# A change to a kernel

A Trainium2 kernel in Tile. Each change is traced through the code before it is run; then its result is given, and at the end why.

## The inputs

From the reference program:

~~~python
D_MODEL = 1024
BATCH = 1
SEQ = 512
DEPTH = 1
N_META = 16
EPS = 1e-6
ATT_HEADS = 8
ATT_HEAD_DIM = 64
ATT_WIDTH = ATT_HEADS * ATT_HEAD_DIM
Q_BLOCK = 128
HGRN_HEADS = 8
HGRN_K = 128
HGRN_V = 128
HGRN_KEY_WIDTH = HGRN_HEADS * HGRN_K
HGRN_WIDTH = HGRN_HEADS * HGRN_V
HGRN_CHUNK = 64
N_GROUPS = 4
EXPERTS_PER_GROUP = 8
N_EXPERTS = N_GROUPS * EXPERTS_PER_GROUP
TOP_K = 2
EXPERT_FF = 512
MOE_BLOCK = 128
IN_SIZES = (ATT_WIDTH, ATT_WIDTH, ATT_WIDTH, ATT_HEADS, HGRN_KEY_WIDTH, HGRN_KEY_WIDTH, HGRN_WIDTH, HGRN_WIDTH, D_MODEL, D_MODEL)
IN_WIDTH = sum(IN_SIZES)
kernel_name = 'hybrid_fox_hgrn2_hier_moe_block'
_drawn_inputs = setup_inputs
def setup_inputs(seed: int = 0) -> dict:
    key = jax.random.key(seed)
    ks = jax.random.split(key, 18)
    n = jax.random.normal
    f32 = jnp.float32
    return {
        'x': n(ks[0], (BATCH, SEQ, D_MODEL), f32),
        'meta_tokens': n(ks[1], (N_META, D_MODEL), f32),
        'norm_mix_w': 1.0 + 0.02 * n(ks[2], (DEPTH, D_MODEL), f32),
        'w_in': n(ks[3], (DEPTH, D_MODEL, IN_WIDTH), f32) * D_MODEL ** -0.5,
        'attn_forget_b': 3.0 + 0.5 * n(ks[4], (DEPTH, ATT_HEADS), f32),
        'hgrn_lb_logits': 0.1 * n(ks[5], (DEPTH + 1, HGRN_KEY_WIDTH), f32),
        'hgrn_norm_w': 1.0 + 0.02 * n(ks[6], (DEPTH, HGRN_V), f32),
        'w_attn_out': n(ks[7], (DEPTH, ATT_WIDTH, D_MODEL), f32) * ATT_WIDTH ** -0.5,
        'w_hgrn_out': n(ks[8], (DEPTH, HGRN_WIDTH, D_MODEL), f32) * HGRN_WIDTH ** -0.5,
        'w_o': n(ks[9], (DEPTH, D_MODEL, D_MODEL), f32) * D_MODEL ** -0.5,
        'norm_ffn_w': 1.0 + 0.02 * n(ks[10], (DEPTH, D_MODEL), f32),
        'w_router_group': n(ks[11], (DEPTH, D_MODEL, N_GROUPS), f32) * D_MODEL ** -0.5,
        'b_router_group': 0.01 * n(ks[12], (DEPTH, N_GROUPS), f32),
        'w_router_expert': n(ks[13], (DEPTH, D_MODEL, N_EXPERTS), f32) * D_MODEL ** -0.5,
        'b_router_expert': 0.01 * n(ks[14], (DEPTH, N_EXPERTS), f32),
        'w_expert_in': n(ks[15], (DEPTH, N_EXPERTS, D_MODEL, 2 * EXPERT_FF), f32) * D_MODEL ** -0.5,
        'w_expert_out': n(ks[16], (DEPTH, N_EXPERTS, EXPERT_FF, D_MODEL), f32) * EXPERT_FF ** -0.5,
        'norm_final_w': 1.0 + 0.02 * n(ks[17], (D_MODEL,), f32),
    }
def setup_inputs(seed=0):
    import zlib
    import numpy as np
    out = dict(_drawn_inputs(seed))
    spreads = {}
    factors = {'norm_mix_w': 2.969,
     'hgrn_norm_w': 16.431,
     'b_router_group': 26.597,
     'b_router_expert': 27.175,
     'norm_final_w': 8.239,
     'norm_ffn_w': 5.762}
    for name, (base, spread) in spreads.items():
        noise = np.random.default_rng([zlib.crc32(name.encode()), seed]).standard_normal(out[name].shape)
        drawn = base * np.exp(spread * noise) if base else spread * noise
        out[name] = jnp.asarray(drawn.astype(out[name].dtype))
    for name, factor in factors.items():
        out[name] = (out[name] * factor).astype(out[name].dtype)
    return out
~~~

## The kernel

This version passes the check below. Parts that the changes do not touch are left out, as marked.

~~~python
from contextlib import ExitStack
import numpy as np
import concourse.bass as bass
import concourse.tile as tile
from concourse import mybir
F32 = mybir.dt.float32
F32R = mybir.dt.float32r
BF16 = mybir.dt.bfloat16
I32 = mybir.dt.int32
U32 = mybir.dt.uint32
AF = mybir.ActivationFunctionType
ALU = mybir.AluOpType
AX = mybir.AxisListType
PSUM = bass.MemoryType.PSUM
M = 16
S = 512
L = M + S
D = 1024
KD = D // 128
NB = S // 128
EPS = 1e-6
NEG = -1.0e30
FAR = float(np.exp(25.0))
SLOT = 4 * L
SLOTS = 13
STREAM = 5
PIECES = 18
NP = 16
RING = 12
AHEAD = 2
class Stage:
    def __init__(self):
        self.side = []
    def add(self, gen):
        self.side.append(gen)
    def step(self, n=1):
        for _ in range(n):
            if not self.side:
                return
            try:
                next(self.side[0])
            except StopIteration:
                self.side.pop(0)
    def drain(self):
        while self.side:
            self.step()
def hybrid_block(tc, I, out, dbg=None):
    nc = tc.nc
    V, A, G, T = nc.vector, nc.scalar, nc.gpsimd, nc.tensor
    ctx = ExitStack()
    with ctx:
        sb = ctx.enter_context(tc.tile_pool(name="sb", bufs=1))
        ps = ctx.enter_context(tc.tile_pool(name="ps", bufs=1, space=PSUM))
        ctx.enter_context(tc.manual_schedule(engines={mybir.EngineType.SP}))
        def st(shape, dt=F32, tag=None, bufs=1, name=None):
            return sb.tile(shape, dt, tag=tag or name, bufs=bufs, name=name or tag)
        def slot(name, n=4, dt=F32, w=None, stream=False):
            t_ = sb.tile([128, SLOT], dt, tag="stream" if stream else "slot", bufs=STREAM if stream else SLOTS, name=name)
            w = w or {4: L, 2: 1024, 1: 2048}[n]
            return t_[:, :n * w].rearrange("p (n w) -> p n w", n=n)
        def piece(name, dt=F32, w=L):
            return sb.tile([128, L], dt, tag="piece", bufs=PIECES, name=name)[:, :w]
        def bank(name, main=False):
            return ps.tile([128, 512], F32, tag="main" if main else "side", bufs=4, name=name)
        ident = st([128, 128], name="ident")
        io = piece("io", F32, 128)
        G.iota(io, pattern=[[1, 128]], base=0, channel_multiplier=-1, allow_small_or_imprecise_dtypes=True)
        V.tensor_scalar(ident, io, 0.0, None, op0=ALU.is_equal)
        identb = st([128, 128], BF16, name="identb")
        V.tensor_copy(identb, ident)
        before = st([128, 128], BF16, name="before")
        V.tensor_scalar(before, io, 0.0, None, op0=ALU.is_gt)
        onesb = st([128, 128], BF16, name="onesb")
        V.memset(onesb, 1.0)
        causal = st([128, 128], BF16, name="causal")
        V.tensor_scalar(causal, io, 0.0, NEG, op0=ALU.is_gt, op1=ALU.mult)
# ... lines 77 to 106 left out
        sel = st([128, 8, 128], BF16, name="sel")
# ... lines 108 to 138 left out
        def rms(src, n, scr):
            ss = st([128, 4], tag="ss", bufs=4, name="ss")
            A.activation(scr[0], src[:, :512], AF.Square, accum_out=ss[:n, 0:1])
            V.scalar_tensor_tensor(scr[1], src[:, 512:], 1.0, src[:, 512:], op0=ALU.mult, op1=ALU.mult,
                                   accum_out=ss[:n, 1:2])
            V.tensor_tensor(ss[:n, 2:3], ss[:n, 0:1], ss[:n, 1:2], op=ALU.add)
            V.tensor_scalar(ss[:n, 2:3], ss[:n, 2:3], 1.0 / D, EPS, op0=ALU.mult, op1=ALU.add)
            G.tensor_tensor(ss[:n, 3:4], ss[:n, 2:3], mhalf[:n, 0:1], op=ALU.pow)
            return ss[:n, 3:4]
        for b in [-1] + list(range(NB)):
            n, src, c0 = (M, xm, 0) if b < 0 else (128, x[b], M + 128 * b)
            y = slot("y", 2)[:, 0]
            r = rms(src, n, [y[:n, :512], y[:n, 512:]])
            V.scalar_tensor_tensor(y[:n], src, r, nmw[:n], op0=ALU.mult, op1=ALU.mult)
            for i in range(2):
                pv = bank("pu").rearrange("p (k t) -> p k t", t=128)
                for k in range(4):
                    T.transpose(pv[:, k, :n], y[:n, 512 * i + 128 * k:512 * i + 128 * k + 128], ident[:n, :n])
                a, b_ = uh[i][:, :, c0:c0 + n], ul[i][:, :, c0:c0 + n]
                A.activation(a, pv[:, :, :n], AF.Copy)
                V.tensor_tensor(b_, pv[:, :, :n], a.bitcast(F32), op=ALU.subtract)
        stage = Stage()
        state = {"n": 0}
        loads, tiles, made = [], [], {}
        def want(src, cols, parts):
            for o in parts:
                tiles.append((len(loads), o, min(parts[1] if len(parts) > 1 else cols, cols - o)))
            loads.append((src, cols))
        want(I["w_fa"], 1024, [0])
# ... lines 168 to 184 left out
        def fetch(i):
            if i < len(loads) and ("l", i) not in made:
                w = slot("w", 1, stream=True)[:, 0]
                nc.sync.dma_start(w[:, :loads[i][1]], loads[i][0])
                made["l", i] = w
        def cut(i):
            if i >= len(tiles) or ("s", i) in made:
                return
            li, o, c = tiles[i]
            fetch(li)
            w = made["l", li][:, o:o + c]
            ws = slot("ws", 2, F32R, stream=True)
            wh, wl = ws[:, 0, :c], ws[:, 1, :c]
            A.activation(wh, w, AF.Copy)
            V.tensor_tensor(wl, w, wh.bitcast(F32), op=ALU.subtract)
            made["s", i] = wh.rearrange("p (k c) -> p k c", c=128), wl.rearrange("p (k c) -> p k c", c=128)
        def weights():
            i = state["n"]
            state["n"] += 1
            fetch(tiles[i][0])
            cut(i)
            if i + 1 < len(tiles):
                for j in range(AHEAD + 1):
                    fetch(tiles[i + 1][0] + j)
                cut(i + 1)
            return made.pop(("s", i))
        def mm3(p, wh, wl, mh, ml, nk):
            for k in range(nk):
                for j, (a, m) in enumerate(((wh, mh), (wh, ml), (wl, mh))):
                    for i, pp in enumerate(p):
                        T.matmul(pp, a[:, k], m(k, i), start=(k == 0 and j == 0), stop=(k == nk - 1 and j == 2))
                stage.step()
        def proj(full):
            wh, wl = weights()
            if full:
                p = [bank("pj", True), bank("pk", True)]
                mm3([a[:, 0:264] for a in p], wh, wl, lambda k, i: uh[k // 4][:, k % 4, 264 * i:264 * i + 264],
                    lambda k, i: ul[k // 4][:, k % 4, 264 * i:264 * i + 264], KD)
                return [a[:, 0:264] for a in p]
            p = bank("pj", True)
            mm3([p], wh, wl, lambda k, i: uh[k // 4][:, k % 4, M:], lambda k, i: ul[k // 4][:, k % 4, M:], KD)
            return p
        def logistic(dst, src, floor=False):
            o = 0
            for p in src:
                A.activation(dst[:, o:o + p.shape[-1]], p, AF.Exp, scale=-1.0)
                o += p.shape[-1]
            if floor:
                V.tensor_scalar(dst, dst, FAR, None, op0=ALU.min)
            A.activation(dst, dst, AF.Ln, bias=1.0)
            A.activation(dst, dst, AF.Exp, scale=-1.0)
        def both(f, dst, src):
            for i in range(2):
                f(dst[:, 264 * i:264 * i + 264], src[i])
        pf = proj(True)
        fz = slot("fz")
        z, az, cf, t2 = (fz[:96, j] for j in range(4))
        both(lambda o, i_: V.tensor_scalar(o, i_[:96], fcol[:96], None, op0=ALU.add), z, pf)
        V.scalar_tensor_tensor(az, z, -1.0, z, op0=ALU.mult, op1=ALU.min)
        A.activation(az, az, AF.Exp)
        A.activation(az, az, AF.Ln, bias=1.0)
        V.scalar_tensor_tensor(z, z, 0.0, az, op0=ALU.min, op1=ALU.subtract)
        V.tensor_tensor_scan(cf, zero1[:96].to_broadcast([96, L]), z, 0.0, op0=ALU.add, op1=ALU.add)
        cb = st([128, L], BF16, name="cb")
        V.memset(cb, 0.0)
        V.tensor_copy(cb[0:96], cf)
        V.tensor_tensor(t2, cf, cb[0:96], op=ALU.subtract)
        V.tensor_copy(cb[32:64], t2[32:64])
        V.tensor_copy(cb[64:96], t2[64:96])
        V.tensor_tensor(t2[64:96], t2[64:96], cb[64:96], op=ALU.subtract)
        V.tensor_copy(cb[64:96], t2[64:96])
        if dbg:
            nc.sync.dma_start(dbg["c"], cf[0:8])
        lb = st([128, 4, 8], name="lb")
        V.tensor_tensor(lb[:, 2], lbl[:, 0], lbl[:, 1], op=ALU.max)
        for r in range(2):
            V.tensor_tensor(lb[:, r], lbl[:, r], lb[:, 2], op=ALU.subtract)
            A.activation(lb[:, r], lb[:, r], AF.Exp)
        V.tensor_tensor(lb[:, 2], lb[:, 0], lb[:, 1], op=ALU.add)
        V.reciprocal(lb[:, 3], lb[:, 2])
        V.tensor_tensor(lb[:, 0], lb[:, 0], lb[:, 3], op=ALU.mult)
        V.tensor_scalar(lb[:, 1], lb[:, 0], -1.0, 1.0, op0=ALU.mult, op1=ALU.add)
        ohT_h = [slot(f"ohh{i}", 4, F32R, S) for i in range(2)]
        ohT_l = [slot(f"ohl{i}", 4, F32R, S) for i in range(2)]
        sT = [st([128, NB, 128], tag="sT", bufs=2, name=f"sT{i}") for i in range(2)]
        sD = [st([128, NB, 32], tag="sD", bufs=2, name=f"sD{i}") for i in range(2)]
        for i in range(2):
            V.memset(sT[i], 0.0)
            V.memset(sD[i], 0.0)
        LEV = (64, 32, 16, 8, 4)
        def hgrn(h, f, b, q, v, g, kd, qe):
            br = b[:, M:]
            def by(ap, w):
                return ap.rearrange("p (c t) -> p c t", t=w)
            ea, eb = slot("ea", 4, F32, S), slot("eb", 4, F32, S)
            fs = slot("fs", 4, F32, S)
            lev = [ea[:, 0], ea[:, 1], ea[:, 2], ea[:, 3], fs[:, 0]]
            qdg, kdg = eb[:, 0], eb[:, 2]
            vt, ss = (by(fs[:, j], 128) for j in (2, 3))
            pv = bank("pv")
            for c in range(NB):
                T.transpose(pv[:, 128 * c:128 * c + 128], v[:, M + 128 * c:M + 128 * c + 128], ident)
            A.activation(vt.rearrange("p c t -> p (c t)"), pv, AF.Copy)
            V.tensor_tensor(by(eb[:, 1], 128), by(br, 128)[:, :, 127:128].to_broadcast([128, 4, 128]), by(br, 128),
                            op=ALU.subtract)
            A.activation(eb[:, 1], eb[:, 1], AF.Exp)
            em = st([128, M], tag="em", bufs=2, name="em")
            A.activation(em, b[:, 0:M], AF.Exp, scale=-1.0, bias=b[:, M - 1:M])
            yield
            def levels(js):
                for j in js:
                    w = LEV[j]
                    n = S // (2 * w)
                    e, bb = by(lev[j], 2 * w), by(br, 2 * w)
                    an = bb[:, :, w - 1:w].to_broadcast([128, n, w])
                    V.tensor_tensor(e[:, :, :w], an, bb[:, :, :w], op=ALU.subtract)
                    V.tensor_tensor(e[:, :, w:], bb[:, :, w:], an, op=ALU.subtract)
            kr = f[:, M:]
            levels((0,))
            V.tensor_tensor(kd[:, M:], kr, eb[:, 1], op=ALU.mult)
            V.tensor_tensor(kd[:, 0:M], f[:, 0:M], em, op=ALU.mult)
            yield
            levels((1,))
            A.activation(ea[:, 0:2], ea[:, 0:2], AF.Exp)
            yield
            pk = bank("pk")
            for c in range(NB - 1):
                T.transpose(pk[:, 128 * c:128 * c + 128], kd[:, M + 128 * c:M + 128 * c + 128], ident)
            kt = st([128, NB - 1, 128], tag="kt", bufs=1, name="kt")
            V.tensor_copy(kt.rearrange("p c t -> p (c t)"), pk[:, :384])
            yield
            pm = bank("pm")
            T.transpose(pm[:M, 0:128], v[:, 0:M], ident)
            T.transpose(pm[:M, 128:256], kd[:, 0:M], ident)
            mt = st([M, 256], tag="mt", bufs=1, name="mt")
            V.tensor_copy(mt, pm[:M, :256])
            A.activation(eb[:, 3], br, AF.Exp)
            yield
            levels((2, 3))
            A.activation(ea[:, 2:4], ea[:, 2:4], AF.Exp)
            yield
            pi = bank("pi")
            T.matmul(pi[:, 0:128], mt[:, 128:256], mt[:, 0:128], start=True, stop=True)
            for c in range(NB - 1):
                T.matmul(pi[:, 128 * c + 128:128 * c + 256], kt[:, c], vt[:, c], start=True, stop=True)
            A.activation(ss[:, 0], pi[:, 0:128], AF.Copy)
            yield
            levels((4,))
            V.tensor_tensor(by(eb[:, 0], 4), by(br, 4), by(br, 4)[:, :, 1:2].to_broadcast([128, 128, 4]), op=ALU.subtract)
            A.activation(fs[:, 0], fs[:, 0], AF.Exp)
            A.activation(eb[:, 2], eb[:, 0], AF.Exp, scale=-1.0)
            A.activation(eb[:, 0], eb[:, 0], AF.Exp)
            yield
            for c in range(NB - 1):
                V.scalar_tensor_tensor(ss[:, c + 1], ss[:, c], eb[:, 3, 128 * c + 127:128 * c + 128],
                                       pi[:, 128 * c + 128:128 * c + 256], op0=ALU.mult, op1=ALU.add)
            yield
            yield
            for j, w in enumerate(LEV):
                e = by(lev[j], 2 * w)
                V.tensor_tensor(e[:, :, :w], e[:, :, :w], by(kr, 2 * w)[:, :, :w], op=ALU.mult)
                V.tensor_tensor(e[:, :, w:], e[:, :, w:], by(q, 2 * w)[:, :, w:], op=ALU.mult)
                yield
            V.tensor_tensor(kdg, kr, eb[:, 2], op=ALU.mult)
            V.tensor_tensor(qdg, q, eb[:, 0], op=ALU.mult)
            yield
            V.tensor_tensor(qe, q, eb[:, 3], op=ALU.mult)
            yield
            yield
            pc, pd = bank("pc"), bank("pd")
            p4, d4 = by(pc, 128), by(pd, 128)
            l64, l32, l16, l8, l4 = lev
            for c in range(NB):
                o = 128 * c
                T.matmul(p4[0:64, c, 64:128], l64[:, o:o + 64], l64[:, o + 64:o + 128], start=True, stop=True)
                for j in range(2):
                    r = slice(64 * j, 64 * j + 32)
                    T.matmul(p4[r, c, 64 * j + 32:64 * j + 64], l32[:, o + 64 * j:o + 64 * j + 32],
                             l32[:, o + 64 * j + 32:o + 64 * j + 64], start=True, stop=True)
                for j in range(4):
                    r, o = slice(32 * j, 32 * j + 32), 128 * c + 32 * j
                    T.matmul(d4[r, c, 0:32], kdg[:, o:o + 32], qdg[:, o:o + 32], start=True, stop=True)
                    for z_, (l, w) in enumerate(((l4, 4), (l8, 8), (l16, 16))):
                        T.matmul(d4[r, c, 32 + 16 * z_:48 + 16 * z_], l[:, o:o + 32],
                                 by(l[:, o:o + 32], 2 * w)[:, :, w:], start=True, stop=True)
                yield
            sc, sd = sT[h % 2], sD[h % 2]
            V.copy_predicated(sd, m4c, d4[:, :, 0:32])
            for z_, w in enumerate((4, 8, 16)):
                V.copy_predicated(sd.rearrange("p c (a t) -> p c a t", t=2 * w)[:, :, :, w:],
                                  mx_[w].rearrange("p c (a t) -> p c a t", t=w),
                                  d4[:, :, 32 + 16 * z_:48 + 16 * z_].rearrange("p c (a t) -> p c a t", t=w))
            A.activation(sc[0:64, :, 64:128], p4[0:64, :, 64:128], AF.Copy)
            A.activation(sc[0:32, :, 32:64], p4[0:32, :, 32:64], AF.Copy)
            A.activation(sc[64:96, :, 96:128], p4[64:96, :, 96:128], AF.Copy)
            for j in range(4):
                r = slice(32 * j, 32 * j + 32)
                if j % 2:
                    A.activation(sc[r, :, r], sd[r], AF.Copy)
                else:
                    V.tensor_copy(sc[r, :, r], sd[r])
            for _ in range(4):
                yield
            po = bank("po")
            for c in range(NB):
                T.matmul(po[:, 128 * c:128 * c + 128], sc[:, c], vt[:, c], start=True, stop=False)
                T.matmul(po[:, 128 * c:128 * c + 128], qe[:, 128 * c:128 * c + 128], ss[:, c], start=False, stop=True)
            sq, on = eb[:, 1], eb[:, 2]
            A.activation(sq, po, AF.Square)
            rs = st([128, 3, 4], tag="rs", bufs=2, name="rs")
            V.tensor_reduce(rs[:, 0], sq.rearrange("p (c t) -> p c t", t=128), axis=AX.X, op=ALU.add)
            V.tensor_scalar(rs[:, 1], rs[:, 0], 1.0 / 128, EPS, op0=ALU.mult, op1=ALU.add)
            G.tensor_tensor(rs[:, 2], rs[:, 1], mhalf[:, 0:4], op=ALU.pow)
            V.tensor_tensor(on.rearrange("p (c t) -> p c t", t=128), po.rearrange("p (c t) -> p c t", t=128),
                            rs[:, 2, :, None].to_broadcast([128, 4, 128]), op=ALU.mult)
            for _ in range(4):
                yield
            oo = eb[:, 0]
            pt = bank("pt")
            for c in range(NB):
                T.transpose(pt[:, 128 * c:128 * c + 128], on[:, 128 * c:128 * c + 128], ident)
            V.scalar_tensor_tensor(oo, pt, hnw, g, op0=ALU.mult, op1=ALU.mult)
            A.activation(ohT_h[h // 4][:, h % 4], oo, AF.Copy)
            V.tensor_tensor(ohT_l[h // 4][:, h % 4], oo, ohT_h[h // 4][:, h % 4].bitcast(F32), op=ALU.subtract)
            yield
        for h in range(8):
            pf = proj(True)
            f, v, b, lf, kd = (piece(n_) for n_ in ("f", "v", "b", "lf", "kd"))
            q, g, qe = (piece(n_, F32, S) for n_ in ("q", "g", "qe"))
            logistic(f, pf, True)
            pi = proj(True)
            both(lambda o, i_: A.activation(o, i_, AF.Copy), v, pi)
            V.tensor_scalar(f, f, lb[:, 1, h:h + 1], lb[:, 0, h:h + 1], op0=ALU.mult, op1=ALU.add)
            A.activation(lf, f, AF.Ln)
            V.tensor_tensor_scan(b, reset, lf, 0.0, op0=ALU.mult, op1=ALU.add)
            V.tensor_scalar(f, f, -1.0, 1.0, op0=ALU.mult, op1=ALU.add)
            pq = proj(False)
            A.activation(q, pq, AF.Copy, scale=128 ** -0.5)
            pg = proj(False)
            logistic(g, [pg])
            stage.add(hgrn(h, f, b, q, v, g, kd, qe))
        mix = [slot(f"mix{i}", 4, F32, S) for i in range(2)]
        for d in range(KD):
            pg = proj(False)
            logistic(mix[d // 4][:, d % 4], [pg])
        stage.drain()
        if dbg:
            for i in range(2):
                nc.sync.dma_start(dbg["ohn"][i], ohT_h[i].bitcast(F32))
        for d in range(KD):
            wh, wl = weights()
            p = bank("py", True)
            mm3([p], wh, wl, lambda k, i: ohT_h[k // 4][:, k % 4], lambda k, i: ohT_l[k // 4][:, k % 4], KD)
            V.tensor_tensor(mix[d // 4][:, d % 4], p, mix[d // 4][:, d % 4], op=ALU.mult)
        oaT_h, oaT_l = slot("oah", 4, F32R, S), slot("oal", 4, F32R, S)
        def attend(pr, q, k, v, on):
            pv = bank("pv")
            for c in range(NB):
                T.transpose(pv[:, 128 * c:128 * c + 128], v[:, M + 128 * c:M + 128 * c + 128], ident)
            pa = slot("pa")
            vt = pa[:, 2, :S].rearrange("p (c t) -> p c t", t=128)
            on = on.rearrange("p (c t) -> p c t", t=128)
            A.activation(vt.rearrange("p c t -> p (c t)"), pv, AF.Copy)
            pm = bank("pm")
            T.transpose(pm[:M, 0:128], v[:, 0:M], ident)
            vm = st([M, 128], tag="mt", bufs=1, name="vm")
            V.tensor_copy(vm, pm[:M, :128])
            rs = st([128, 8], tag="rsa", bufs=2, name="rsa")
            yield
            for hh in range(2):
                hd = slice(64 * hh, 64 * hh + 64)
                pt_ = slot("pts", 16, F32, 128)
                pts, pmt = pt_[:, :10], pt_[:M, 12:16]
                tr = iter(())
                for i in range(NB):
                    P = M + 128 * i
                    qt = q[hd, 128 * i:128 * i + 128]
                    j = 4 * hh + i
                    pe = pa[:, j % 2]
                    parts = [(bank("s"), 0, P + 128)] if i < 3 else [(bank("s"), 0, P), (bank("s2"), P, 128)]
                    for (sp, k0, n) in parts:
                        T.matmul(sp[:, :n], qt, k[hd, k0:k0 + n], start=True, stop=False)
                        T.matmul(sp[:, :n], sel[:, 2 * pr + hh], cb[:, k0:k0 + n], start=False, stop=(k0 + n <= P))
                        if k0 + n > P:
                            T.matmul(sp[:, n - 128:n], identb, causal, start=False, stop=True)
                    yield
                    mx = st([128, 4], tag="mx", bufs=4, name="mx")
                    for jj, (sp, k0, n) in enumerate(parts):
                        V.tensor_reduce(mx[:, jj:jj + 1], sp[:, :n], axis=AX.X, op=ALU.max, negate=True)
                    if i == 3:
                        V.tensor_tensor(mx[:, 0:1], mx[:, 0:1], mx[:, 1:2], op=ALU.min)
                    for jj, (sp, k0, n) in enumerate(parts):
                        A.activation(pe[:, k0:k0 + n], sp[:, :n], AF.Exp, bias=mx[:, 0:1],
                                     accum_out=rs[:, j:j + 1] if jj == 0 else mx[:, 2:3])
                    if i == 3:
                        V.tensor_tensor(rs[:, j:j + 1], rs[:, j:j + 1], mx[:, 2:3], op=ALU.add)
                    yield
                    yield from tr
                    def turned(i, pe):
                        pt = bank("ptr")
                        for c in range(i + 1):
                            T.transpose(pt[:, 128 * c:128 * c + 128], pe[:, M + 128 * c:M + 128 * c + 128], ident)
                        o = i * (i + 1) // 2
                        V.tensor_copy(pts[:, o:o + i + 1].rearrange("p c t -> p (c t)"), pt[:, :128 * (i + 1)])
                        yield
                        pt2 = bank("ptm")
                        T.transpose(pt2[:M, :128], pe[:, 0:M], ident)
                        V.tensor_copy(pmt[:, i], pt2[:M, :128])
                        yield
                    tr = turned(i, pe)
                yield from tr
                po = bank("poa")
                for i in range(NB):
                    o = i * (i + 1) // 2
                    T.matmul(po[:, 64 * i:64 * i + 64], pmt[:, i], vm[:, hd], start=True, stop=False)
                    for c in range(i + 1):
                        T.matmul(po[:, 64 * i:64 * i + 64], pts[:, o + c], vt[:, c, hd], start=False, stop=(c == i))
                V.reciprocal(rs[:, 4 * hh:4 * hh + 4], rs[:, 4 * hh:4 * hh + 4])
                V.tensor_tensor(on[:, :, hd], po[:, :256].rearrange("p (c t) -> p c t", t=64),
                                rs[:, 4 * hh:4 * hh + 4, None].to_broadcast([128, 4, 64]), op=ALU.mult)
                yield
            pt = bank("pt")
            for c in range(NB):
                T.transpose(pt[:, 128 * c:128 * c + 128], on[:, c], ident)
            A.activation(oaT_h[:, pr], pt, AF.Copy)
            V.tensor_tensor(oaT_l[:, pr], pt, oaT_h[:, pr].bitcast(F32), op=ALU.subtract)
            yield
        for pr in range(4):
            pk = proj(True)
            k_, v_, q_, on_ = piece("k"), piece("v"), piece("q", F32, S), piece("on", F32, S)
            both(lambda o, i_: A.activation(o, i_, AF.Copy), k_, pk)
            pq = proj(False)
            A.activation(q_, pq, AF.Copy, scale=0.125)
            pv_ = proj(True)
            both(lambda o, i_: A.activation(o, i_, AF.Copy), v_, pv_)
            stage.add(attend(pr, q_, k_, v_, on_))
        ga = [piece(f"ga{d}", F32, S) for d in range(KD)]
        for d in range(KD):
            pg = proj(False)
            logistic(ga[d], [pg])
        stage.drain()
        if dbg:
            nc.sync.dma_start(dbg["oa"], oaT_h.bitcast(F32))
        mhl = [slot(f"mhl{b}", 2, F32R) for b in range(NB)]
        mixh, mixl = ([m[:, j].rearrange("p (d t) -> p d t", d=KD) for m in mhl] for j in range(2))
        for d in range(KD):
            wh, wl = weights()
            p = bank("py", True)
            mm3([p], wh, wl, lambda k, i: oaT_h[:, k], lambda k, i: oaT_l[:, k], 4)
            g, t = ga[d], mix[d // 4][:, d % 4]
            V.tensor_tensor(g, p, g, op=ALU.mult)
            V.tensor_tensor(t, t, g, op=ALU.add)
            for b in range(NB):
                tt = t[:, 128 * b:128 * b + 128]
                A.activation(mixh[b][:, d], tt, AF.Copy)
                V.tensor_tensor(mixl[b][:, d], tt, mixh[b][:, d].bitcast(F32), op=ALU.subtract)
        if dbg:
            for b in range(NB):
                nc.sync.dma_start(dbg["mixed"][b], mixh[b].bitcast(F32))
        nffn = [piece(f"nffn{n}", F32, S) for n in range(2)]
        for n in range(2):
            nc.sync.dma_start(nffn[n], I["norm_ffn"][:, 512 * n:512 * n + 512].to_broadcast([128, 512]))
        wr = st([128, KD, 36], name="wrt")
        nc.sync.dma_start(wr, I["w_rt"])
        br = st([128, 36], name="brt")
        nc.sync.dma_start(br, I["b_rt"].to_broadcast([128, 36]))
        iota32 = st([128, 32], name="iota32")
        G.iota(iota32, pattern=[[1, 32]], base=0, channel_multiplier=0, allow_small_or_imprecise_dtypes=True)
# ... lines 553 to 560 left out
        def route(tb):
            vhl = slot("vhl", 2, F32R)
            vh.append(vhl[:, 0])
            vl.append(vhl[:, 1])
            vi = [piece(f"vi{n}", F32, S) for n in range(2)]
            vT = [piece(f"vT{n}", F32, S).rearrange("p (k t) -> p k t", t=128) for n in range(2)]
            r = rms(x[tb], 128, vi)
            for n in range(2):
                c = slice(512 * n, 512 * n + 512)
                V.scalar_tensor_tensor(vi[n], x[tb][:, c], r, nffn[n], op0=ALU.mult, op1=ALU.mult)
                A.activation(vh[tb][:, c], vi[n], AF.Copy)
                pv = bank("pvt").rearrange("p (k t) -> p k t", t=128)
                for k in range(4):
                    T.transpose(pv[:, k], vi[n][:, 128 * k:128 * k + 128], ident)
                A.activation(vT[n], pv, AF.Copy)
            for n in range(2):
                c = slice(512 * n, 512 * n + 512)
                V.tensor_tensor(vl[tb][:, c], vi[n], vh[tb][:, c].bitcast(F32), op=ALU.subtract)
            pl = bank("plg")
            for k in range(KD):
                T.matmul(pl[:, :36], vT[k // 4][:, k % 4], wr[:, k], start=(k == 0), stop=(k == KD - 1))
            lg = st([128, 40], tag="lg", bufs=2, name="lg")
            V.memset(lg[:, 4:8], NEG)
            V.tensor_tensor(lg[:, 0:4], pl[:, 0:4], br[:, 0:4], op=ALU.add)
            V.tensor_tensor(lg[:, 8:40], pl[:, 4:36], br[:, 4:36], op=ALU.add)
            m = st([128, 64], tag="rt", bufs=2, name="rt")
            mi = st([128, 16], U32, tag="rti", bufs=2, name="rti")
            V.max(m[:, 0:8], lg[:, 0:8])
            V.max_index(mi[:, 0:8], m[:, 0:8], lg[:, 0:8])
            V.tensor_scalar(m[:, 8:9], m[:, 0:1], -1.0, None, op0=ALU.mult)
            A.activation(m[:, 9:13], lg[:, 0:4], AF.Exp, bias=m[:, 8:9], accum_out=m[:, 13:14])
            V.reciprocal(m[:, 14:15], m[:, 13:14])
            V.tensor_copy(m[:, 15:16], mi[:, 0:1])
            V.tensor_scalar(m[:, 16:20], iota32[:, 0:4], m[:, 15:16], NEG, op0=ALU.not_equal, op1=ALU.mult)
            em = st([128, 32], tag="emr", bufs=2, name="emr")
            V.tensor_tensor(em.rearrange("p (g e) -> p g e", g=4), lg[:, 8:40].rearrange("p (g e) -> p g e", g=4),
                            m[:, 16:20, None].to_broadcast([128, 4, 8]), op=ALU.add)
            V.max(m[:, 24:32], em)
            V.max_index(mi[:, 8:16], m[:, 24:32], em)
            V.tensor_tensor(m[:, 32:33], m[:, 25:26], m[:, 24:25], op=ALU.subtract)
            A.activation(m[:, 33:34], m[:, 32:33], AF.Exp)
            V.tensor_scalar(m[:, 34:35], m[:, 33:34], 1.0, None, op0=ALU.add)
            V.reciprocal(m[:, 35:36], m[:, 34:35])
            V.tensor_tensor(m[:, 36:37], m[:, 35:36], m[:, 14:15], op=ALU.mult)
            V.tensor_tensor(m[:, 37:38], m[:, 36:37], m[:, 33:34], op=ALU.mult)
            V.tensor_copy(m[:, 38:40], mi[:, 8:10])
            o1 = st([128, 4, 32], tag="o1", bufs=2, name="o1")
            for j in range(2):
                V.tensor_scalar(o1[:, j], iota32, m[:, 38 + j:39 + j], None, op0=ALU.is_equal)
            V.tensor_tensor(o1[:, 2], o1[:, 0], o1[:, 1], op=ALU.add)
            V.tensor_copy(ob[:, tb], o1[:, 2])
            V.tensor_scalar(o1[:, 1], o1[:, 1], m[:, 37:38], None, op0=ALU.mult)
            V.scalar_tensor_tensor(o1[:, 3], o1[:, 0], m[:, 36:37], o1[:, 1], op0=ALU.mult, op1=ALU.add)
            V.tensor_tensor(gate[:, tb], o1[:, 3, 0:16], o1[:, 3, 16:32], op=ALU.add)
            pr = bank("prk")
            for j in range(tb):
                T.matmul(pr[:, :32], onesb, ob[:, j], start=(j == 0), stop=False)
            T.matmul(pr[:, :32], before, ob[:, tb], start=(tb == 0), stop=True)
            V.scalar_tensor_tensor(rm[:, tb], pr[:, :32], 1.0, o1[:, 2], op0=ALU.add, op1=ALU.mult)
        def count():
            pc = bank("pcn")
            for j in range(NB):
                T.matmul(pc[:, :32], onesb, ob[:, j], start=(j == 0), stop=(j == NB - 1))
            V.tensor_scalar(extra[:, 0], pc[:, :32], 64.0, None, op0=ALU.is_gt)
            for j in range(1, NB):
                V.scalar_tensor_tensor(extra[:, 0], pc[:, :32], 64.0 + 128 * j, extra[:, 0], op0=ALU.is_gt, op1=ALU.add)
            V.tensor_reduce(extra[:, 1, 0:1], extra[:, 0], axis=AX.X, op=ALU.add)
            V.tensor_copy(extrai[:, 0:32], extra[:, 0])
            V.tensor_copy(extrai[:, 32:33], extra[:, 1, 0:1])
        chunks = {}
        def ahead(i):
            if i < 12 * NP and i not in chunks:
                w = slot("ch", 1, stream=i % RING >= RING - STREAM)[:, 0]
                nc.sync.dma_start(w, I["w_e"][i])
                chunks[i] = w
        def chunk(i):
            ahead(i)
            for j in range(i + 1, i + RING):
                ahead(j)
            return chunks.pop(i)
        for n in range(2):
            def part(p, tb, k, ab):
                cc = slice(512 * (k % 2), 512 * (k % 2) + 512)
                a, b_ = (z_.rearrange("p k c -> p (k c)")[:, cc] for z_ in ab)
                mh, ml = mixh[tb][:, k], mixl[tb][:, k]
                T.matmul(p, mh, a, start=(k == 0), stop=False)
                T.matmul(p, ml, a, start=False, stop=False)
                T.matmul(p, mh, b_, start=False, stop=(k == KD - 1))
            def add(p, tb):
                c = slice(512 * n, 512 * n + 512)
                V.tensor_tensor(x[tb][:, c], p, x[tb][:, c], op=ALU.add)
            if n == 0:
# ... lines 653 to 658 left out
                for tb in range(NB):
                    add(pp[tb], tb)
            else:
                ws = [weights() for _ in range(4)]
                for i in range(RING):
                    ahead(i)
                for tb in range(NB):
# ... lines 666 to 669 left out
                    route(tb)
        stage.drain()
        count()
        if dbg:
            for tb in range(NB):
                nc.sync.dma_start(dbg["h1"][128 * tb:128 * tb + 128], x[tb])
        J = {}
        def places(p):
            P_ = piece("P", F32R, S).rearrange("p (b t) -> p b t", b=NB)
            V.tensor_tensor(P_.rearrange("p b (e s) -> p b e s", e=2), iota1[:, None, None, :].to_broadcast([128, NB, 2, 64]),
                            rm.rearrange("p b (e j) -> p b e j", e=2)[:, :, :, p:p + 1].to_broadcast([128, NB, 2, 64]),
                            op=ALU.is_equal)
            J[p] = P_
        def gather(p):
            P_ = J[p]
            pg = [bank("pg") for _ in range(2)]
            xg = [piece(f"xg{n}", F32, S) for n in range(2)]
            for n in range(2):
                for tb in range(NB):
                    for j, vv in enumerate((vh, vl)):
                        T.matmul(pg[n], P_[:, tb], vv[tb][:, 512 * n:512 * n + 512],
                                 start=(tb == 0 and j == 0), stop=(tb == NB - 1 and j == 1))
                A.activation(xg[n], pg[n], AF.Copy)
            J[p] = [P_, xg]
        def turn(p):
# ... lines 695 to 704 left out
            PT = piece("PT", F32R, S)
# ... lines 706 to 744 left out
        def scatter(p):
            PT, yh, yl = J.pop(p)
            for tb in range(NB):
                for n in range(2):
                    po = bank("pout")
                    T.matmul(po, PT[:, tb], yh[n], start=True, stop=False)
                    T.matmul(po, PT[:, tb], yl[n], start=False, stop=True)
                    c = slice(512 * n, 512 * n + 512)
                    V.scalar_tensor_tensor(x[tb][:, c], po, gate[:, tb, p:p + 1], x[tb][:, c], op0=ALU.mult, op1=ALU.add)
                    yield
                if p == NP - 1:
                    finish(tb)
# ... lines 757 to 759 left out
        def finish(tb):
            o = [piece(f"o{n}", F32, S) for n in range(2)]
            r = rms(x[tb], 128, o)
            for n in range(2):
                c = slice(512 * n, 512 * n + 512)
                V.scalar_tensor_tensor(o[n], x[tb][:, c], r, nfin[n], op0=ALU.mult, op1=ALU.mult)
                nc.sync.dma_start(out[128 * tb:128 * tb + 128, c], o[n])
# ... lines 767 to 778 left out
        for _ in fill:
            pass
        with tc.If(nc.values_load(extrai[0:1, 32:33], min_val=0, max_val=16) > 0):
# ... lines 782 to 785 left out
            for half in range(2):
                with tc.For_i(0, 16) as p:
# ... lines 788 to 791 left out
                    with tc.For_i(0, nb):
                        P_ = piece("Px", F32R, S).rearrange("p (b t) -> p b t", b=NB)
# ... lines 794 to 796 left out
                        PT = piece("PTx", F32R, S).rearrange("p (b t) -> p b t", b=NB)
# ... lines 798 to 852 left out
    def tiles(m):
        k, c = m.shape
        return m.reshape(k // 128, 128, c // 128, 128).transpose(2, 1, 0, 3).reshape(c // 128, 128, k)
# ... lines 856 to 867 left out
    def pairs(m, n=2):
        t = tiles(m)
        return t.reshape(8 // n, n, 128, -1).transpose(0, 2, 1, 3).reshape(8 // n, 128, -1)
# ... lines 871 to 881 left out
def kernel(**inputs):
    import concourse.bacc as bacc
    from concourse.bass_utils import run_bass_kernel_spmd
    nc = bacc.Bacc("TRN2", target_bir_lowering=False, num_devices=1)
    arrays = lay_out({k: np.asarray(v) for k, v in inputs.items()})
    ins = {k: nc.dram_tensor(k, a.shape, mybir.dt.from_np(a.dtype), kind="ExternalInput").ap() for k, a in arrays.items()}
    out = nc.dram_tensor("out", (1, S, D), F32, kind="ExternalOutput").ap()
    with tile.TileContext(nc) as tc:
        hybrid_block(tc, ins, out.rearrange("b s d -> (b s) d"))
    r = run_bass_kernel_spmd(nc, [arrays], core_ids=[0])
    return r.results[0]["out"]
~~~

## The check

Each version is built for the chip and then run in the instruction-level simulator with its race detector on. The run must end, and the outputs must be finite and agree with the reference within bounds. A version can fail by a data race, a semaphore race, a deadlock, NaN or inf, wrong values, a read of memory that it has not written, or a refusal by the build. The simulator fills memory that was never written with NaN and refuses most reads of bytes that still belong to an earlier tile. Tile gives a tile its slot at its first write; tiles of one tag take their slots in the order in which the code first writes them, while other ready work may be reordered; a deadlock over slots is found when the kernel is built. The race detector takes semaphore waits and drains, with what follows from them, as order. Queue order serves between TensorE's matmuls and transposes, except in the row-tile case below; on another engine it does not order a compute instruction's write after an earlier compute instruction's read, whatever the distance. It also counts as data races, when nothing orders them, two engines on one PSUM bank and 32-partition quadrant, reads included; two matmuls from different row tiles of one tiling mode into one bank and quadrant; and two Pool instructions in which different Q7 cores both read or both write the same 16 partitions, the cores being counted from each operand's start partition. A wait on an engine's compute instruction covers its earlier compute instructions. Most reads of SBUF or PSUM bytes last written under another tensor's name are refused, padding included.

## Change 1, to the kernel above

~~~diff
--- before.py
+++ after.py
@@ -300,9 +300,10 @@
                     V.tensor_tensor(e[:, :, :w], an, bb[:, :, :w], op=ALU.subtract)
                     V.tensor_tensor(e[:, :, w:], bb[:, :, w:], an, op=ALU.subtract)
             kr = f[:, M:]
-            levels((0,))
             V.tensor_tensor(kd[:, M:], kr, eb[:, 1], op=ALU.mult)
             V.tensor_tensor(kd[:, 0:M], f[:, 0:M], em, op=ALU.mult)
+            yield
+            levels((0,))
             yield
             levels((1,))
             A.activation(ea[:, 0:2], ea[:, 0:2], AF.Exp)
@@ -344,7 +345,8 @@
                 e = by(lev[j], 2 * w)
                 V.tensor_tensor(e[:, :, :w], e[:, :, :w], by(kr, 2 * w)[:, :, :w], op=ALU.mult)
                 V.tensor_tensor(e[:, :, w:], e[:, :, w:], by(q, 2 * w)[:, :, w:], op=ALU.mult)
-                yield
+                if j % 2:
+                    yield
             V.tensor_tensor(kdg, kr, eb[:, 2], op=ALU.mult)
             V.tensor_tensor(qdg, q, eb[:, 0], op=ALU.mult)
             yield
@@ -397,7 +399,7 @@
             G.tensor_tensor(rs[:, 2], rs[:, 1], mhalf[:, 0:4], op=ALU.pow)
             V.tensor_tensor(on.rearrange("p (c t) -> p c t", t=128), po.rearrange("p (c t) -> p c t", t=128),
                             rs[:, 2, :, None].to_broadcast([128, 4, 128]), op=ALU.mult)
-            for _ in range(4):
+            for _ in range(6):
                 yield
             oo = eb[:, 0]
             pt = bank("pt")
@@ -437,87 +439,95 @@
             mm3([p], wh, wl, lambda k, i: ohT_h[k // 4][:, k % 4], lambda k, i: ohT_l[k // 4][:, k % 4], KD)
             V.tensor_tensor(mix[d // 4][:, d % 4], p, mix[d // 4][:, d % 4], op=ALU.mult)
         oaT_h, oaT_l = slot("oah", 4, F32R, S), slot("oal", 4, F32R, S)
-        def attend(pr, q, k, v, on):
+        def attend(pr, q, k, v):
+            pa = slot("pa")
+            pe, vt = pa[:, 0:3], pa[:, 3, :S].rearrange("p (c t) -> p c t", t=128)
             pv = bank("pv")
             for c in range(NB):
                 T.transpose(pv[:, 128 * c:128 * c + 128], v[:, M + 128 * c:M + 128 * c + 128], ident)
-            pa = slot("pa")
-            vt = pa[:, 2, :S].rearrange("p (c t) -> p c t", t=128)
-            on = on.rearrange("p (c t) -> p c t", t=128)
             A.activation(vt.rearrange("p c t -> p (c t)"), pv, AF.Copy)
+            yield
             pm = bank("pm")
             T.transpose(pm[:M, 0:128], v[:, 0:M], ident)
             vm = st([M, 128], tag="mt", bufs=1, name="vm")
             V.tensor_copy(vm, pm[:M, :128])
-            rs = st([128, 8], tag="rsa", bufs=2, name="rsa")
-            yield
-            for hh in range(2):
-                hd = slice(64 * hh, 64 * hh + 64)
-                pt_ = slot("pts", 16, F32, 128)
-                pts, pmt = pt_[:, :10], pt_[:M, 12:16]
-                tr = iter(())
-                for i in range(NB):
-                    P = M + 128 * i
-                    qt = q[hd, 128 * i:128 * i + 128]
-                    j = 4 * hh + i
-                    pe = pa[:, j % 2]
-                    parts = [(bank("s"), 0, P + 128)] if i < 3 else [(bank("s"), 0, P), (bank("s2"), P, 128)]
-                    for (sp, k0, n) in parts:
-                        T.matmul(sp[:, :n], qt, k[hd, k0:k0 + n], start=True, stop=False)
-                        T.matmul(sp[:, :n], sel[:, 2 * pr + hh], cb[:, k0:k0 + n], start=False, stop=(k0 + n <= P))
+            yield
+            hd = [slice(64 * h, 64 * h + 64) for h in range(2)]
+            pt_ = [slot("pt", 1)[:, 0] for _ in range(2)]
+            pts = [p[:, 0:1664] for p in pt_]
+            META = (1664, 1792, 1920, 896)
+            def turned(i, ps_):
+                pm = bank("ptm")
+                for h in range(2):
+                    pt = bank("ptr")
+                    for c in range(i + 1):
+                        T.transpose(pt[:, 128 * c:128 * c + 128], ps_[h][:, M + 128 * c:M + 128 * c + 128], ident)
+                    T.transpose(pm[:M, 128 * h:128 * h + 128], ps_[h][:, 0:M], ident)
+                    dst = bass.AP(pts[h].tensor, pts[h].offset + 128 * i, [list(pts[h].ap[0]), [384, i + 1], [1, 128]])
+                    V.tensor_copy(dst, pt[:, :128 * (i + 1)].rearrange("p (c t) -> p c t", t=128))
+                    V.tensor_copy(pt_[h][:M, META[i]:META[i] + 128], pm[:M, 128 * h:128 * h + 128])
+                    yield
+            tr = iter(())
+            for i in range(NB):
+                P = M + 128 * i
+                qt = [q[hd[h], 128 * i:128 * i + 128] for h in range(2)]
+                sp = [bank("s") for _ in range(2)]
+                if i < 3:
+                    parts = [[(sp[h], 0, P + 128)] for h in range(2)]
+                else:
+                    s2 = bank("s2")
+                    parts = [[(sp[h], 0, P), (s2[:, 128 * h:128 * h + 128], P, 128)] for h in range(2)]
+                for j in range(len(parts[0])):
+                    for h in range(2):
+                        p_, k0, n = parts[h][j]
+                        T.matmul(p_[:, :n], qt[h], k[hd[h], k0:k0 + n], start=True, stop=False)
+                    for h in range(2):
+                        p_, k0, n = parts[h][j]
+                        T.matmul(p_[:, :n], sel[:, 2 * pr + h], cb[:, k0:k0 + n], start=False, stop=(k0 + n <= P))
                         if k0 + n > P:
-                            T.matmul(sp[:, n - 128:n], identb, causal, start=False, stop=True)
-                    yield
-                    mx = st([128, 4], tag="mx", bufs=4, name="mx")
-                    for jj, (sp, k0, n) in enumerate(parts):
-                        V.tensor_reduce(mx[:, jj:jj + 1], sp[:, :n], axis=AX.X, op=ALU.max, negate=True)
+                            T.matmul(p_[:, n - 128:n], identb, causal, start=False, stop=True)
+                yield
+                ps_ = [pe[:, (2 * i + h) % 3] for h in range(2)]
+                for h in range(2):
+                    mx = st([128, 8], tag="mx", bufs=4, name="mx")
+                    for jj, (p_, k0, n) in enumerate(parts[h]):
+                        V.tensor_reduce(mx[:, jj:jj + 1], p_[:, :n], axis=AX.X, op=ALU.max, negate=True)
                     if i == 3:
                         V.tensor_tensor(mx[:, 0:1], mx[:, 0:1], mx[:, 1:2], op=ALU.min)
-                    for jj, (sp, k0, n) in enumerate(parts):
-                        A.activation(pe[:, k0:k0 + n], sp[:, :n], AF.Exp, bias=mx[:, 0:1],
-                                     accum_out=rs[:, j:j + 1] if jj == 0 else mx[:, 2:3])
+                    for jj, (p_, k0, n) in enumerate(parts[h]):
+                        A.activation(ps_[h][:, k0:k0 + n], p_[:, :n], AF.Exp, bias=mx[:, 0:1],
+                                     accum_out=mx[:, 2 + jj:3 + jj])
                     if i == 3:
-                        V.tensor_tensor(rs[:, j:j + 1], rs[:, j:j + 1], mx[:, 2:3], op=ALU.add)
+                        V.tensor_tensor(mx[:, 2:3], mx[:, 2:3], mx[:, 3:4], op=ALU.add)
+                    V.reciprocal(mx[:, 4:5], mx[:, 2:3])
+                    V.tensor_scalar(ps_[h][:, :P + 128], ps_[h][:, :P + 128], mx[:, 4:5], None, op0=ALU.mult)
                     yield
-                    yield from tr
-                    def turned(i, pe):
-                        pt = bank("ptr")
-                        for c in range(i + 1):
-                            T.transpose(pt[:, 128 * c:128 * c + 128], pe[:, M + 128 * c:M + 128 * c + 128], ident)
-                        o = i * (i + 1) // 2
-                        V.tensor_copy(pts[:, o:o + i + 1].rearrange("p c t -> p (c t)"), pt[:, :128 * (i + 1)])
-                        yield
-                        pt2 = bank("ptm")
-                        T.transpose(pt2[:M, :128], pe[:, 0:M], ident)
-                        V.tensor_copy(pmt[:, i], pt2[:M, :128])
-                        yield
-                    tr = turned(i, pe)
-                yield from tr
-                po = bank("poa")
-                for i in range(NB):
-                    o = i * (i + 1) // 2
-                    T.matmul(po[:, 64 * i:64 * i + 64], pmt[:, i], vm[:, hd], start=True, stop=False)
-                    for c in range(i + 1):
-                        T.matmul(po[:, 64 * i:64 * i + 64], pts[:, o + c], vt[:, c, hd], start=False, stop=(c == i))
-                V.reciprocal(rs[:, 4 * hh:4 * hh + 4], rs[:, 4 * hh:4 * hh + 4])
-                V.tensor_tensor(on[:, :, hd], po[:, :256].rearrange("p (c t) -> p c t", t=64),
-                                rs[:, 4 * hh:4 * hh + 4, None].to_broadcast([128, 4, 64]), op=ALU.mult)
+                    next(tr, None)
+                    yield
+                tr = turned(i, ps_)
                 yield
-            pt = bank("pt")
+            yield from tr
+            po = bank("poa")
+            for h in range(2):
+                for (o, c0, n) in ((META[0], 0, 384), (META[3], 384, 128)):
+                    T.matmul(po[hd[h], c0:c0 + n], vm[:, hd[h]], pt_[h][:M, o:o + n], start=True, stop=False)
             for c in range(NB):
-                T.transpose(pt[:, 128 * c:128 * c + 128], on[:, c], ident)
-            A.activation(oaT_h[:, pr], pt, AF.Copy)
-            V.tensor_tensor(oaT_l[:, pr], pt, oaT_h[:, pr].bitcast(F32), op=ALU.subtract)
+                for h in range(2):
+                    T.matmul(po[hd[h], 128 * c:], vt[:, c, hd[h]], pt_[h][:, 512 * c:384 * c + 512],
+                             start=False, stop=(c == NB - 1))
+                yield
+            A.activation(oaT_h[:, pr], po, AF.Copy)
+            V.tensor_tensor(oaT_l[:, pr], po, oaT_h[:, pr].bitcast(F32), op=ALU.subtract)
             yield
         for pr in range(4):
             pk = proj(True)
-            k_, v_, q_, on_ = piece("k"), piece("v"), piece("q", F32, S), piece("on", F32, S)
+            k_, v_, q_ = piece("k"), piece("v"), piece("q", F32, S)
             both(lambda o, i_: A.activation(o, i_, AF.Copy), k_, pk)
             pq = proj(False)
             A.activation(q_, pq, AF.Copy, scale=0.125)
             pv_ = proj(True)
             both(lambda o, i_: A.activation(o, i_, AF.Copy), v_, pv_)
-            stage.add(attend(pr, q_, k_, v_, on_))
+            stage.add(attend(pr, q_, k_, v_))
         ga = [piece(f"ga{d}", F32, S) for d in range(KD)]
         for d in range(KD):
             pg = proj(False)
~~~

### Trace

1. Hunks in order.
   - `hgrn`: `levels((0,))` (writes `ea[:, 0]`) moves after the two `kd` writes, with one extra yield.
   - `hgrn` level loop: a yield only for odd `j`.
   - `hgrn`: 6 yields instead of 4 before `pt`.
   - `attend`: `on` is dropped. `pa` is one "slot" tile holding three score rows and `vt`. Two "slot" tiles `pt` replace `pts`, with a hand-built AP as destination. Heads run in pairs. After `pv` and `pm`, the side banks are `s`, `s`, `s2`, `ptm`, `ptr`, `poa`. `mx` is 8 wide. Rows are normalised before turning. `po` is written with dimensions on partitions.
   - Caller: the piece `on` is gone.

2. `hgrn` order. Does anything read `ea[:, 0]` before the moved `levels((0,))`? The first reader is `A.activation(ea[:, 0:2], ea[:, 0:2], AF.Exp)`, after `levels((1,))`, still later. `kd` needs `f`, `eb[:, 1]` and `em`, all written before the first yield. Yield count: +1 for the move, 5 to 2 in the loop (j = 1, 3), +2 late, so net zero. Pacing per head keeps its total, and `stage.drain()` finishes the rest. Closed.

3. Slots and pieces in `attend`. Each call takes one `pa` and two `pt`, three as before (`pa` plus two `pts`). `slot("pt", 1)` has w = 2048, within SLOT = 4·528 = 2112. Pieces fall from 4 to 3 per `pr`. Yields are 2 + 4·(1+4+1) + 2 + 4 + 1 = 33. The three projections give 24 steps per `pr`, so after the first `add` 72 steps pass before `ga`; about two calls are finished and at most 6 pieces plus 8 `ga` are live, under 18. No slot cycle appears.

4. Layout of `pt`. Block i, chunk c goes to 128i + 384c.
   - c = 0: 0, 128, 256, 384, read as 0:512.
   - c = 1: 512, 640, 768, read as 512:896.
   - c = 2: 1024, 1152, read as 1024:1280.
   - c = 3: 1536, read as 1536:1664.
   
   Meta rows sit at 1664, 1792, 1920, and at 896 to 1024 for i = 3, which is the gap between c = 1 and c = 2. Reads 1664:2048 and 896:1024 match. The custom AP steps inside one row, with dim 0 taken from `pts[h].ap[0]`, so partitions stay legal. Every byte read is written first. Closed.

5. Score-row rotation `(2*i + h) % 3`: i=0 uses 0,1; i=1 uses 2,0; i=2 uses 1,2; i=3 uses 0,1. Is row 0 overwritten at i=1, h=1 before `turned(0)` reads it? `next(tr, None)` after h=0 runs the h=0 turn, reading row 0, before h=1's exp is traced. At i=2, h=0 writes row 1 after the second `next` read it. At i=3, h=0 writes row 0 after `turned(1)` h=1 read it. Tile tracks those dependences. The generator suspended at its last yield has no work left. Closed.

6. Side banks, 4 slots. At i=3: `s`, `s`, `s2`, then `ptr` for h=0, and `ptm` fifth. `ptm` can take the slot of the first `s`, whose last reader is the h=0 exp, traced before `next(tr)`. The second `ptr` can take the slot of the second `s`, read by h=1's exp, also earlier, or another that is free. No deadlock.

7. Score matmuls at i < 3. For h=0 the operands start at partition 0 with K=64, for h=1 at partition 64. They are different row tiles of one mode, but write `sp[0]` and `sp[1]`, two PSUM tiles and so two banks. The following `sel` and `identb` matmuls use all 128 rows. Closed for i = 0, 1, 2.

8. Score matmuls at i = 3, j = 1. `s2 = bank("s2")` is one bank, and `parts` gives head 0 columns 0:128 and head 1 columns 128:256. The first h loop issues, back to back,
   `T.matmul(p_[:, :n], qt[h], k[hd[h], k0:k0 + n], start=True, stop=False)`
   with k0 = 400, n = 128: h=0 on rows 0–63 into `s2[:, 0:128]`, h=1 on rows 64–127 into `s2[:, 128:256]`. Both cover all four quadrants of that bank. Does anything order them? Both are TensorE instructions with disjoint columns, and no other instruction stands between them. A slot wait for `s2` sits before the first, not between the two. The Trainium skill, on the PSUM page, states that different row tiles may not access the same bank at once and that software must synchronise them; its measurement has the collision raised for one bank and quadrant. Queue order does not serve here, and Tile leaves such a pair to queue order. The old code gave each head its own `s2`, so the two row tiles never shared a bank. The pair is an unordered conflict in every call, on every schedule.

9. Written-bits in the same place. h=1's `start=True` clears the bits of the whole bank over its quadrants, head 0's columns included. Head 0's `sel` matmul with `start=False` then finds clear bits and overwrites, losing its q·k for the diagonal block. The PSUM page of the Trainium skill describes exactly this: a second `first_mm` makes the earlier group's next matmul overwrite, with no error. Values for head 0, block 3 would be wrong as well.

10. `po`. Per head, the META loop issues `start=True` on columns 0:384, then `start=True` on 384:512 of the same bank and quadrants. The second clears the bits of 0:384, so the c = 0 matmul with `start=False` overwrites there and the meta-token contribution of blocks 0–2 is lost. Heads use partitions 0–63 and 64–127, so different quadrants, and K is 16 from row 0 or 128, so no 64-row pair meets here. A second wrong-value fault, not a race.

11. Remaining accesses. `mx[:, 2 + jj:3 + jj]` is written before `reciprocal`; the 2-wide sum is formed for i = 3. `vm` is `[16, 128]`, and `po` is read only after the c loop. Lines 77 to 106 and 108 to 138, which fill `sel` and others, are left out but their use is unchanged.

12. Weighing. Steps 9 and 10 give finite wrong values on a chip. Step 8 is an unordered pair from different row tiles in one bank and quadrant, certain in the first `attend` call, and is met during the run by the race detector, before any comparison. The forecast is a data race on `s2`, with wrong values behind it.

Verdict before the run: it fails with a data race (chance of passing: 3 in 100).

### Result

The version failed with a data race.

~~~text
PsumBankConflict: PSUM bank conflict (core 0): PE WRITE(s2_4163) and the earlier PE WRITE(s2_4163) both use PSUM bank 0, partitions 0-31, and nothing orders them: the earlier instruction is PE instruction #2706 and engine PE is only synchronized with PE instructions through #2686. PSUM collision: two Tensor Engine matmuls from different row tiles (stationary operands at SBUF partitions 0 and 64, tiling mode 64x128) write the same PSUM bank quadrant (partitions 0-127 and 0-127) without ordering. The PE array runs different row tiles of one tiling mode concurrently; on trn2 this is NRT error 1004 (PSUM_COLLISION) at 4 or more fp32 columns per matmul and silently wrong sums at 1-2 columns.
Prior Instruction I-4168 :  PE Matmult wait:S[DVE_49]>=567 out=[dt.float32@s2_4163_set:[[512, 128], [1, 128]]] in=[dt.float32@k_3851_set+400:[[528, 64], [1, 128]], dt.float32@q_3853_set+384:[[528, 64], [1, 128]]] start_tensor_calc=True stop_tensor_calc=False tile_size=(64, 128) tile_position=(0, 0) 
Current Instruction I-4169 :  PE Matmult out=[dt.float32@s2_4163_set+128:[[512, 128], [1, 128]]] in=[dt.float32@k_3851_set+34192:[[528, 64], [1, 128]], dt.float32@q_3853_set+34176:[[528, 64], [1, 128]]] start_tensor_calc=True stop_tensor_calc=False tile_size=(64, 128) tile_position=(64, 0) 
~~~

## Trying a fix

Step 8 found it: I-4168 is head 0 (tile_position (0, 0), k_3851 offset 400), I-4169 head 1 ((64, 0), output s2_4163 offset 128), PE synchronized only through #2686. Steps 9 and 10 name the start-flag losses in `s2` and `po`, mended here too.

~~~diff
--- before.py
+++ after.py
@@ -479,8 +479,8 @@
                     parts = [[(sp[h], 0, P), (s2[:, 128 * h:128 * h + 128], P, 128)] for h in range(2)]
                 for j in range(len(parts[0])):
-                    for h in range(2):
+                    for h in range(2 - j):
                         p_, k0, n = parts[h][j]
                         T.matmul(p_[:, :n], qt[h], k[hd[h], k0:k0 + n], start=True, stop=False)
-                    for h in range(2):
+                    for h in range(2 - j):
                         p_, k0, n = parts[h][j]
                         T.matmul(p_[:, :n], sel[:, 2 * pr + h], cb[:, k0:k0 + n], start=False, stop=(k0 + n <= P))
@@ -490,4 +490,9 @@
                 ps_ = [pe[:, (2 * i + h) % 3] for h in range(2)]
                 for h in range(2):
+                    if i == 3 and h == 1:
+                        p_, k0, n = parts[h][1]
+                        T.matmul(p_, qt[h], k[hd[h], k0:k0 + n], start=True, stop=False)
+                        T.matmul(p_, sel[:, 2 * pr + h], cb[:, k0:k0 + n], start=False, stop=False)
+                        T.matmul(p_, identb, causal, start=False, stop=True)
                     mx = st([128, 8], tag="mx", bufs=4, name="mx")
                     for jj, (p_, k0, n) in enumerate(parts[h]):
@@ -509,11 +514,11 @@
             yield from tr
             po = bank("poa")
-            for h in range(2):
-                for (o, c0, n) in ((META[0], 0, 384), (META[3], 384, 128)):
-                    T.matmul(po[hd[h], c0:c0 + n], vm[:, hd[h]], pt_[h][:M, o:o + n], start=True, stop=False)
             for c in range(NB):
                 for h in range(2):
                     T.matmul(po[hd[h], 128 * c:], vt[:, c, hd[h]], pt_[h][:, 512 * c:384 * c + 512],
-                             start=False, stop=(c == NB - 1))
+                             start=(c == 0), stop=(c == NB - 1))
+                    if c == 0:
+                        for (o, c0, n) in ((META[0], 0, 384), (META[3], 384, 128)):
+                            T.matmul(po[hd[h], c0:c0 + n], vm[:, hd[h]], pt_[h][:M, o:o + n], start=False, stop=False)
                 yield
             A.activation(oaT_h[:, pr], po, AF.Copy)
~~~

Head 1's `s2` matmuls now follow head 0's reads of that bank; Tile serializes engines within one tensor's bank, which orders the row tiles and makes the later bit clearing harmless. In `po`, each head's 512-column c = 0 matmul opens its quadrants once, before the meta additions. Bank, slot and yield counts stay unchanged. The main risk is a same-bank wait missing for disjoint columns, or a later fault in the hand-built access pattern that this stop hid. Chance of passing: 85 in 100.

The patched version passed the check.

The pass confirms that the patched version is ordered on the paths that were run and gives values within bounds for these inputs; it was not run on a chip. The patch cures the fault: head 1's `s2` matmuls wait for head 0's reads of that bank. It gives up the overlap of the two heads' diagonal scores at `i == 3`. A bank `s2` for each head would also keep these row tiles apart. The `po` hunk was not tested alone, so the run does not prove its need.

## Why change 1 failed

The deciding rule is in the PSUM page of the Trainium skill and in the message: TensorE queue order does not separate different row tiles of one tiling mode writing one bank and quadrant, and disjoint columns do not help. In the passing kernel before the change, `bank("s2")` was taken once per head, and the heads ran one after the other. Two such tiles are either in different banks or, where the later one takes over the slot of the earlier one, ordered by the wait for that tile's last use.

A chip would be harmed: the message gives error 1004 on trn2 for such pairs at 4 or more fp32 columns, and these have 128.

The trace in hindsight. The forecast was right, and step 8 decided it. One remark in step 8 goes too far: that the row tiles of the old code "never shared a bank" does not follow from each head having its own `s2` tile. The side tiles share four slots, so the two could use one bank at different times, with the wait for the slot between them.

Steps 9 and 10, wrong values from cleared bits, were not run to a comparison in the failing version. The patched version has neither: head 1's `start=True` in `s2` comes after head 0's scores there have been read, and in `po` the full-width matmul has `start=(c == 0)` and comes first, with the META matmuls after it at `start=False`.

To carry over. When a change brings matmuls of different row tiles of one tiling mode together, such as two heads whose K = 64 operands start at partitions 0 and 64, check that they write different PSUM banks or different quadrants, or that a wait, as in the patch, or an explicit drain orders them; disjoint columns of one bank and queue order do not protect them; check too that a second `start=True` in the bank does not clear an open group's bits.
